# A change to a kernel

A Trainium2 kernel in raw Bass. Each change is traced through the code before it is run; then its result is given, and at the end why.

## The inputs

From the reference program:

~~~python
D_MODEL = 1024
BATCH = 1
SEQ = 512
DEPTH = 2
DEC_BATCH = 8
DEC_SEQ = 1
PAST_LEN = 2048
PAGE_SIZE = 128
N_A_LAYERS = DEPTH // 2
N_B_LAYERS = DEPTH - N_A_LAYERS
D_FF = 2816
HG_HEADS = 8
HG_DK = D_MODEL // HG_HEADS
HG_DV = D_MODEL // HG_HEADS
HG_CHUNK = 64
MLA_HEADS = 8
QK_NOPE = 128
QK_ROPE = 64
V_HEAD = 128
KV_RANK = 256
Q_RANK = 384
ROPE_THETA = 10000.0
Q_BLOCK = 128
EPS = 1e-6
SM_SCALE = (QK_NOPE + QK_ROPE) ** -0.5
kernel_name = 'hgrn2_mla_yoco_macaron_step'
_drawn_inputs = setup_inputs
def setup_inputs(seed: int = 0) -> dict:
    key = jax.random.key(seed)
    ks = iter(jax.random.split(key, 40))
    D = D_MODEL
    n_pages = PAST_LEN // PAGE_SIZE
    n_pool = (DEC_BATCH * n_pages * 5) // 4
    def nrm(shape, scale):
        return scale * jax.random.normal(next(ks), shape, jnp.float32)
    def gain(shape):
        return 1.0 + nrm(shape, 0.02)
    page_table = jax.random.permutation(next(ks), n_pool)[: DEC_BATCH * n_pages]
    page_table = page_table.reshape(DEC_BATCH, n_pages).astype(jnp.int32)
    return {
        'x_prompt': nrm((BATCH, SEQ, D), 1.0),
        'x_sample': nrm((DEC_BATCH, DEC_SEQ, D), 1.0),
        'c_prompt': nrm((BATCH, D), 1.0),
        'c_sample': nrm((DEC_BATCH, D), 1.0),
        'state_hgrn': nrm((N_A_LAYERS, DEC_BATCH, HG_HEADS, HG_DK, HG_DV), 0.5),
        'cache_ckv': nrm((n_pool, PAGE_SIZE, KV_RANK), 1.0),
        'cache_krope': nrm((n_pool, PAGE_SIZE, QK_ROPE), 1.0),
        'page_table': page_table,
        'w_ada': nrm((DEPTH, D, 9 * D), 0.5 * D ** -0.5),
        'b_ada': nrm((DEPTH, 9 * D), 0.02),
        'g_norm': gain((DEPTH, 3, D)),
        'w_ffn_gu': nrm((DEPTH, 2, D, 2 * D_FF), D ** -0.5),
        'w_ffn_down': nrm((DEPTH, 2, D_FF, D), D_FF ** -0.5),
        'hg_w_in': nrm((N_A_LAYERS, D, 4 * D), D ** -0.5),
        'hg_lb': nrm((N_A_LAYERS + 1, D), 0.5),
        'hg_g_out': gain((N_A_LAYERS, D)),
        'hg_w_out': nrm((N_A_LAYERS, D, D), D ** -0.5),
        'kv_w_ada': nrm((D, 2 * D), 0.5 * D ** -0.5),
        'kv_b_ada': nrm((2 * D,), 0.02),
        'kv_g_norm': gain((D,)),
        'kv_w_down': nrm((D, KV_RANK + QK_ROPE), D ** -0.5),
        'kv_g_latent': gain((KV_RANK,)),
        'kv_w_uk': nrm((KV_RANK, MLA_HEADS, QK_NOPE), KV_RANK ** -0.5),
        'kv_w_uv': nrm((KV_RANK, MLA_HEADS, V_HEAD), KV_RANK ** -0.5),
        'q_w_down': nrm((N_B_LAYERS, D, Q_RANK), D ** -0.5),
        'q_g_norm': gain((N_B_LAYERS, Q_RANK)),
        'q_w_up': nrm((N_B_LAYERS, Q_RANK, MLA_HEADS, QK_NOPE + QK_ROPE), Q_RANK ** -0.5),
        'attn_w_out': nrm((N_B_LAYERS, MLA_HEADS * V_HEAD, D), (MLA_HEADS * V_HEAD) ** -0.5),
        'g_final': gain((D,)),
    }
def setup_inputs(seed=0):
    import zlib
    import numpy as np
    out = dict(_drawn_inputs(seed))
    spreads = {}
    factors = {'cache_ckv': 5.157,
     'cache_krope': 8.0,
     'g_norm': 3.114,
     'hg_g_out': 8.0,
     'kv_g_norm': 8.438,
     'kv_g_latent': 8.012,
     'q_g_norm': 8.0,
     'g_final': 2.732,
     'kv_b_ada': 2.759}
    for name, (base, spread) in spreads.items():
        noise = np.random.default_rng([zlib.crc32(name.encode()), seed]).standard_normal(out[name].shape)
        drawn = base * np.exp(spread * noise) if base else spread * noise
        out[name] = __import__('jax').numpy.asarray(drawn.astype(out[name].dtype))
    for name, factor in factors.items():
        out[name] = (out[name] * factor).astype(out[name].dtype)
    return out
~~~

## The kernel

This version passes the check below. Parts that the changes do not touch are left out, as marked.

~~~python
from contextlib import ExitStack, contextmanager
import concourse.bass as bass
from concourse import mybir
F32 = mybir.dt.float32
F32R = mybir.dt.float32r
U32 = mybir.dt.uint32
I32 = mybir.dt.int32
ALU = mybir.AluOpType
ACT = mybir.ActivationFunctionType
AX_X = mybir.AxisListType.X
P = 128
D = 1024
KD = D // P
# ... lines 14 to 16 left out
HT = NT // 2
DFF = 2816
MF = DFF // P
MFA = 12
MFB = MF - MFA
H = 8
KV = 256
RK = KV // P
RQ = 384
QK = RQ // P
ROPE = 64
PAST = 2048
PAGE = 128
NPG = PAST // PAGE
SEQS = 1 + NS
# ... lines 32 to 37 stand in the diff
ADA_L = 9 * D // ADA_W
C_L0, C_KV, C_L1 = 0, 72, 88
# ... lines 40 to 42 left out
NEG = -3.0e38
K_ID, K_ROT, K_CAUS, K_COMB, K_NEW, K_END = 0, 128, 256, 384, 400, 464
ADA_FIRST = 14
ADA_FFN = MF
ADA_TAIL = ADA_L - ADA_FFN - H
SLOTS = 2 * ADA_L + H + 4 * (MF + 16) + 2 * H + 2 + 2 + 12 + 1 + 2 * 4
class Tally:
    def __init__(self):
        self.n, self.per, self.i = {}, {}, None
    def add(self, key, by=1):
        self.n[key] = self.n.get(key, 0) + by
    def at(self, key, extra=0, times=1):
        v = self.n.get(key, 0) * times + extra
        if self.i is not None and self.per.get(key, 0):
            return self.i * (self.per[key] * times) + v
        return v
    @contextmanager
    def loop(self, eng, count, per):
        before = dict(self.n)
        with eng.Fori(0, count) as i:
            self.i, self.per = i, per
            yield i
        self.i = None
        for k in list(self.n):
            step = self.n[k] - before.get(k, 0)
            assert step == per.get(k, 0), (k, step, per.get(k, 0))
            self.n[k] = before.get(k, 0) + count * step
        self.per = {}
def hgrn_events(project):
    t = (lambda a, n: [("tiles", a, n)]) if project else (lambda a, n: [])
    ada = (lambda j: [("ada", j, 0)]) if project else (lambda j: [])
    comb = (lambda j: [("comb", j, 0)]) if project else (lambda j: [])
# ... lines 75 to 83 left out
def build(nc, a, y_prompt, y_sample, st_prompt, st_sample, ckv_prompt, kr_prompt, ckv_sample, kr_sample):
    ctx = ExitStack()
    with ctx:
        at = [(nc.sbuf_base + 63) // 64 * 64]
        def place(name, shape, dt=F32, where=None):
            words = 1
            for s in shape[1:]:
                words *= s
            off = at[0] if where is None else where
            if where is None:
                at[0] += (4 * words + 63) // 64 * 64
            return nc.alloc_sbuf_tensor_at(name, list(shape), dt, offset=off)
        def group(first, *parts):
            out, off = [], first
            for name, shape, dt in parts:
                words = 1
# ... lines 100 to 104 left out
        def sem(name):
            return ctx.enter_context(nc.semaphore(name))
# ... lines 107 to 115 stand in the diff
        amod = place("amod", [P, KD, SEQS])
        gate = place("gate", [P, KD * SEQS])
        sc18 = place("sc18", [P, KD, 2 * SEQS], F32R)
# ... lines 119 to 122 left out
        comb = cst[0:2 * SEQS, K_COMB:K_COMB + SEQS]
# ... lines 124 to 165 left out
        (qz, qc_hi, qc_lo, qn, qrz, qr, kn, vh, ukt), e8 = group(
            ar, ("qz", [P, QK, NT], F32), ("qc_hi", [P, QK, NT], F32R), ("qc_lo", [P, QK, NT], F32R),
            ("qn", [P, 2, NT], F32), ("qrz", [P, NT], F32), ("qr", [P, 2, NT], F32), ("kn", [P, 2, NP], F32),
            ("vh", [P, 4, 2 * P], F32), ("ukt", [P, 2, RK, P], F32))
# ... lines 170 to 183 left out
        ps = ctx.enter_context(nc.psum_tensor("ps", [P, 8, 512], F32))
        pair = [ps[:, 2 * b:2 * b + 2, 0:HT] for b in range(3)]
# ... lines 186 to 191 left out
        landed = [sem(f"weights_landed{r}") for r in range(RAW)]
        hi_done = sem("hi_half_written")
        split_done = sem("lo_half_written")
        slot_used = sem("slot_multiplied")
# ... lines 196 to 205 left out
        chain = sem("vector_step")
# ... lines 207 to 212 left out
        gate_done = sem("gate_chunk_multiplied")
# ... lines 214 to 236 left out
        z_done = sem("latent_chunk_multiplied")
# ... lines 238 to 292 left out
        def _(sp):
            T = Tally()
            def slot(loads):
# ... lines 296 to 304 stand in the diff
                def loads(w):
                    d = w[:, 0:kn * width].rearrange("p (k n) -> p k n", k=kn)
                    return [(d[:, 0:h, :], view[:, k0:k0 + h, bass.ds(col, width)]),
                            (d[:, h:kn, :], view[:, k0 + h:k0 + kn, bass.ds(col, width)])]
                return slot(loads)
            def gate_up(view, m):
                def loads(w):
                    d = w.rearrange("p (k g n) -> p k g n", k=KD, g=2)
                    return [(d[:, :, g, :], view[:, :, g, bass.ds(m * P, P)]) for g in range(2)]
# ... lines 314 to 324 left out
            def ffn(l, j, ada=None):
                for m0, mn, kn in ((0, MFA, MFA // 2), (MFA, MFB, MFB // 2)):
                    if ada is not None:
                        view, first = ada
                        with T.loop(sp, mn // 2, {"slot": 4}) as i:
                            for q in range(2):
                                gate_up(gu_v[l, j], i * 2 + (m0 + q))
                                columns(view, i * (2 * ADA_W) + (first + m0 + q) * ADA_W, ADA_W)
                    else:
                        with T.loop(sp, mn // 4, {"slot": 4}) as i:
                            for q in range(4):
                                gate_up(gu_v[l, j], i * 4 + (m0 + q))
                        for q in range(mn // 4 * 4, mn):
                            gate_up(gu_v[l, j], m0 + q)
                    with T.loop(sp, 2, {"slot": 4}) as i:
                        for q in range(2):
                            for s in range(2):
                                columns(dn_v[l, j], i * 512 + q * 256, 256, m0 + s * kn, kn)
            def hgrn_project(h):
                def loads(w, g0=0):
                    d = w.rearrange("p (k g n) -> p k g n", k=KD, g=2)
                    return [(d[:, :, g, :], hg_v[:, :, g0 + g, bass.ds(h * P, P)]) for g in range(2)]
# ... lines 347 to 368 left out
            for hp in range(4):
                def loads(w, hp=hp):
                    d = w[:, 0:QK * 384].rearrange("p (k n) -> p k n", k=QK)
                    out = []
                    for s in range(2):
                        out.append((d[:, :, s * P:(s + 1) * P], qu_v[:, :, 2 * hp + s, 0:P]))
                        out.append((d[:, :, 256 + s * ROPE:256 + (s + 1) * ROPE], qu_v[:, :, 2 * hp + s, P:P + ROPE]))
                    return out
# ... lines 377 to 401 left out
        def _(pool):
# ... lines 403 to 468 left out
                pool.wait_ge(nat_out[j], 64)
                pool.wait_ge(y_out[j], 32)
# ... lines 471 to 482 stand in the diff
                    pe.matmul(out[:, t, :], wh, xh[:, c], start=start, stop=False)
# ... lines 484 to 495 stand in the diff
            def ada():
# ... lines 497 to 507 stand in the diff
            def ada_comb():
                pe.wait_ge(rows_copied, T.at("ada"))
                if T.n.get("comb", 0) or T.i is not None:
                    pe.wait_ge(mods_added, T.at("comb"))
# ... lines 512 to 529 left out
            def sum_squares(n, out=2):
# ... lines 531 to 535 left out
                    mm.then_inc(stats_done, 1)
                T.add("sq", n)
# ... lines 538 to 546 stand in the diff
                chunk(pair[1], hi, lo, P, hn_hi, hn_lo, KD).then_inc(slot_used, 1)
                if fresh:
                    T.add("hn", KD)
                T.add("up")
                T.add("slot")
            def down(kn):
                with T.loop(pe, 2, {"slot": 4, "res": 4}):
# ... lines 554 to 560 stand in the diff
                                for k in range(kn):
                                    c = slice(m * P, (m + 1) * P)
                                    mm = tile(pair[m], hi[:, k, c], lo[:, k, c], hid_hi[:, s * kn + k, :],
                                              hid_lo[:, s * kn + k, :], s == 0 and k == 0, s == 1 and k == kn - 1)
                                if s == 1 and m == 0:
                                    mm.then_inc(res_done, 1)
                            mm.then_inc(slot_used, 1)
                            T.add("slot")
                        T.add("res", 2)
            def ffn(with_ada):
                for half, mn in ((0, MFA), (1, MFB)):
                    pe.wait_ge(x_upd, T.at("res", 2))
                    by_hand = 2 if with_ada else mn % 4 or 4
                    for m in range(by_hand):
                        hidden(half == 0 and m == 0, with_ada and (half or m))
                        if with_ada:
                            ada()
                    if with_ada:
                        with T.loop(pe, (mn - 2) // 2, {"slot": 4, "up": 2, "ada": 2, "comb": 2}):
                            for q in range(2):
                                hidden(False, True)
                                ada()
                    else:
                        with T.loop(pe, (mn - by_hand) // 4, {"slot": 4, "up": 4}):
                            for q in range(4):
                                hidden()
                    T.add("hid", mn)
                    pe.wait_ge(hid_done, T.at("hid"))
                    down(mn // 2)
                if with_ada:
                    ada_comb()
# ... lines 592 to 601 stand in the diff
                    T.add("slot")
                    T.add("res", 2)
            def hgrn_step(events, q, first):
# ... lines 605 to 610 left out
                for kind, j, n in events:
                    if kind == "tiles":
                        for idx in range(j, j + n):
                            c, k = divmod(idx, KD)
# ... lines 615 to 633 stand in the diff
                            mm = tile(pair[c % 2], hi[:, k, col:col + P], lo[:, k, col:col + P], hn_hi[:, k, :],
                                      hn_lo[:, k, :], k == 0, k == 7)
                            if k == 7:
                                mm.then_inc(slot_used if c % 2 else proj_mid, 1)
# ... lines 638 to 740 left out
            per = {"slot": 8, "ada": 4, "comb": 4, "proj": 2, "att": 30, "att0": 15, "att1": 15, "level": 16, "head": 2}
# ... lines 742 to 747 left out
            out_projection(True)
            sum_squares(KD)
# ... lines 750 to 762 stand in the diff
            pe.wait_ge(z_read, 2)
            sum_squares(RK, 1)
# ... lines 765 to 767 left out
            mm.then_inc(z_done, 1)
# ... lines 769 to 778 left out
            sum_squares(KD)
            ffn(False)
# ... lines 781 to 791 stand in the diff
                T.add("slot")
            pe.wait_ge(z_read, 5)
            sum_squares(QK, 1)
# ... lines 795 to 801 stand in the diff
                if hp:
                    pe.wait_ge(o_read, 2 * hp)
                chunk(pair[1], hi, lo, P, qc_hi, qc_lo, QK).then_inc(q_done, 1)
                pe.wait_ge(q_copied, 6 * hp + 1)
                chunk(pair[0], hi, lo, 2 * P, qc_hi, qc_lo, QK).then_inc(slot_used, 1)
                T.add("slot")
                pe.wait_ge(q_copied, 6 * hp + 3)
                for t in range(2):
# ... lines 810 to 816 stand in the diff
                        pe.matmul(ps[:, s, :], wh, ck_hi[:, r, 0:NP], start=(r == 0), stop=False)
# ... lines 818 to 838 left out
                mm.then_inc(slot_used, 1)
                T.add("slot")
                pe.matmul(ps[0:ROPE, 4 + b, 4 * NS:5 * NS], ident[:, ROPE:P], qr[:, 1, NP:NT], start=True, stop=True
                          ).then_inc(att_done[b], 1)
# ... lines 843 to 849 stand in the diff
                        th, tl = ck_hi[:, r, c * P:(c + 1) * P], ck_lo[:, r, c * P:(c + 1) * P]
                        pe.matmul(o, th, hi[:, r, :], start=(r == 0), stop=False)
                        pe.matmul(o, tl, hi[:, r, :], start=False, stop=False)
                        mm = pe.matmul(o, th, lo[:, r, :], start=False, stop=(r == 1))
                mm.then_inc(slot_used, 1)
# ... lines 855 to 887 left out
            per = {"seq": 2, "seq0": 1, "seq1": 1, "ct": 8}
            with T.loop(pe, NS // 2, per):
                for q in range(2):
# ... lines 891 to 940 left out
                    for r in range(RK):
                        mm = pe.transpose(ps[:, 7, r * H:(r + 1) * H], ol[:, r * P:(r + 1) * P], ident[0:H, 0:H])
                    mm.then_inc(olt_done, 1)
# ... lines 944 to 950 stand in the diff
                for r in range(RK):
                    wh, wl = hi[:, r, h * P:(h + 1) * P], lo[:, r, h * P:(h + 1) * P]
# ... lines 953 to 955 left out
            mm.then_inc(slot_used, 1)
# ... lines 957 to 973 left out
        def _(act):
            T = Tally()
            def split_hi():
# ... lines 977 to 992 stand in the diff
                act.wait_ge(slot_used, T.at("slot", 1))
                if T.n.get("ada", 0):
                    act.wait_ge(comb_done, T.at("ada"))
                act.activation(rows[:], ps[0:2 * SEQS, 6, 0:ADA_W], ACT.Copy).then_inc(rows_copied, 1)
                T.add("slot")
                T.add("ada")
# ... lines 999 to 1008 left out
            def squares(n, source):
                for c in range(n):
                    src = source(c)
                    if T.n.get("sq", 0) + c >= 2:
                        act.wait_ge(stats_done, T.at("sq", c - 1))
                    act.activation(sq[:, c % 2, :], src, ACT.Square).then_inc(sq_done, 1)
# ... lines 1015 to 1019 left out
            def x_chunk(first):
                def source(c):
                    if first:
                        act.wait_ge(x_placed, KD + 1)
                    else:
                        act.wait_ge(x_upd, T.at("res", 3 + c - KD))
# ... lines 1026 to 1038 left out
            def hidden():
                split_hi()
                act.wait_ge(gate_done, T.at("up", 1))
                if T.n.get("up", 0) >= 2:
                    act.wait_ge(up_read, T.at("up"))
                act.activation(two(sg[:, T.n.get("up", 0) % 2, :]), pair[0], ACT.Silu).then_inc(gate_read, 1)
                T.add("up")
                T.add("slot")
            def down(last=False):
                if last:
                    for _ in range(8):
                        split_hi()
                    T.add("slot", 8)
                else:
                    with T.loop(act, 2, {"slot": 4, "split": 4}):
                        for _ in range(4):
                            split_hi()
                            T.add("slot")
            def ffn(with_ada, last=False):
                for half, mn in ((0, MFA), (1, MFB)):
                    by_hand = 2 if with_ada else mn % 4 or 4
                    for m in range(by_hand):
                        hidden()
                        if with_ada:
                            ada()
                    if with_ada:
                        with T.loop(act, (mn - 2) // 2, {"slot": 4, "split": 4, "up": 2, "ada": 2}):
                            for q in range(2):
                                hidden()
                                ada()
                    else:
                        with T.loop(act, (mn - by_hand) // 4, {"slot": 4, "split": 4, "up": 4}):
                            for q in range(4):
                                hidden()
                    down(last and half == 1)
                T.add("res", 2 * KD)
            def out_projection():
                for _ in range(4):
                    split_hi()
                    T.add("slot")
                T.add("res", KD)
            def hgrn_step(events, q, h):
# ... lines 1081 to 1085 left out
                for kind, j, n in events:
                    if kind == "tiles":
                        if j % 16 == 0:
                            split_hi()
                        for c in range(4):
                            if not j < 8 * (c + 1) <= j + n:
                                continue
                            if c == 0:
                                act.wait_ge(proj_mid, T.at("proj", 1, 2))
                                act.activation(two(sgq[:]), pair[0], ACT.Sigmoid).then_inc(act_part, 1)
                            elif c == 1:
                                act.wait_ge(slot_used, T.at("slot", 1))
                                act.activation(two(s1[:]), pair[1], ACT.Sigmoid)
                                act.activation(two(s2[:]), pair[1], ACT.Sigmoid, scale=-1.0).then_inc(f_read, 1)
                                T.add("slot")
                            elif c == 2:
                                act.wait_ge(proj_mid, T.at("proj", 2, 2))
                                act.activation(two(vv[:, 1 - q, :]), pair[0], ACT.Copy).then_inc(i_read, 1)
# ... lines 1104 to 1110 left out
                    elif kind == "vt":
                        src, done, count, read = att()
                        act.wait_ge(done, count)
                        act.activation(vn[:].rearrange("p c k -> p (c k)"), src, ACT.Copy).then_inc(read, 1)
                    elif kind == "kt":
                        src, done, count, read = att()
                        act.wait_ge(done, count)
                        act.activation(kn_n[:].rearrange("p c k -> p (c k)"), src, ACT.Copy).then_inc(read, 1)
                    elif kind == "outer":
                        src, done, count, read = att()
# ... lines 1121 to 1126 left out
                    elif kind == "out":
                        src, done, count, read = att()
                        act.wait_ge(done, count)
                        act.activation(og[:, bass.ds(h, 1), 0:NP], src.unsqueeze(1), ACT.Copy).then_inc(read, 1)
                    elif kind == "outs":
                        src, done, count, read = att()
# ... lines 1133 to 1160 left out
                T.add("hnd", H)
            act.sem_inc(gate_read, 1)
# ... lines 1163 to 1169 stand in the diff
            act.activation(bias[:, 0:C_L1], ps[:, 5, 128:128 + C_L1], ACT.Copy).then_inc(start_c, 1)
            act.activation(bias[:, C_L1:NMOD], ps[:, 5, 256:256 + NMOD - C_L1], ACT.Copy).then_inc(start_c, 1)
# ... lines 1172 to 1180 left out
            per = {"slot": 8, "split": 8, "ada": 4, "proj": 2, "att": 30, "att0": 15, "att1": 15, "head": 2}
# ... lines 1182 to 1192 left out
            act.wait_ge(z_done, 1)
            act.activation(two(z[:, 0, :]), pair[0], ACT.Copy).then_inc(z_read, 1)
            act.wait_ge(slot_used, T.at("slot", 1))
            act.activation(two(z[:, 1, :]), pair[1], ACT.Copy).then_inc(z_read, 1)
# ... lines 1197 to 1204 left out
            for t in range(5):
# ... lines 1206 to 1209 left out
                dst = nat[:, t % 2, :] if t < 4 else ckn[:]
# ... lines 1211 to 1232 left out
            for hp in range(4):
# ... lines 1234 to 1248 left out
                src, done, count, read = att()
# ... lines 1250 to 1259 left out
                for u in range(9):
                    if u < 8:
                        w = 8 * hp + u
                        n = (u % 4 + 1) * P
                        src, done, count, read = att()
# ... lines 1265 to 1273 left out
            per = {"seq": 2, "ct": 8}
            with T.loop(act, NS // 2, per):
                for q in range(2):
                    def copy_pages(g):
                        b = 4 * (g % 2)
                        act.wait_ge(ct_t, T.at("ct", g + 1))
                        act.activation(cts[g % 2][:, 0:2, :], ps[:, b:b + 2, :], ACT.Copy).then_inc(ct_copied_a, 1)
# ... lines 1281 to 1297 left out
                    act.activation(pts[:, 0:NPG, :].rearrange("p a h -> p (a h)"), ps[:, 7, 0:NPG * H], ACT.Copy)
                    act.activation(pts[0:NS, NPG, :], ps[0:NS, 7, NPG * H:(NPG + 1) * H], ACT.Copy).then_inc(pts_copied, 1)
                    T.add("seq")
            T.add("slot")
            out_projection()
            norm(C_L1 + 48)
            ffn(False, True)
            squares(KD, x_chunk(False))
            take_root(KD)
            for w in range(10):
                t, half = divmod(w, 2)
                act.wait_ge(y_t, w + 1)
                if t in (2, 3) and half == 0:
                    act.wait_ge(y_out[t % 2], 16)
                n = P if t < 4 else NS
                dst = ynat[:, t % 2, half * 512:(half + 1) * 512] if t < 4 else yns[:, half * 512:(half + 1) * 512]
                act.activation(dst, ps[0:n, 4 + w % 4, :], ACT.Copy).then_inc(y_copied, 1)
        @block.vector
        def _(dve):
            T = Tally()
            def link(ins):
                ins.then_inc(chain, 1)
                T.add("chain")
                dve.wait_ge(chain, T.at("chain"))
            def split_lo():
# ... lines 1323 to 1333 stand in the diff
                dve.tensor_tensor(mods[:, bass.ds(col, 2), :], ps[:, 7, 0:2 * SEQS].rearrange("p (c s) -> p c s", c=2),
                                  bias[:, bass.ds(col, 2)].unsqueeze(2).broadcast_to([P, 2, SEQS]), ALU.add
                                  ).then_inc(mods_added, 1)
                T.add("comb")
            def ada(col):
                split_lo()
                T.add("slot")
                add_mods(col)
# ... lines 1342 to 1356 left out
            def norm(base, gain, gate_base, factor):
                dve.wait_ge(mods_added, T.at("comb"))
# ... lines 1359 to 1383 left out
            def hidden(m, col=None):
                split_lo()
                if col is not None:
                    add_mods(col)
                dve.wait_ge(slot_used, T.at("slot", 1))
                dve.wait_ge(gate_read, T.at("up", 2))
                if T.n.get("up", 0):
                    dve.wait_ge(hid_done, T.at("up"))
                dve.tensor_tensor(two(hf[:]), pair[1], two(sg[:, T.n.get("up", 0) % 2, :]), ALU.mult).then_inc(up_read, 1)
                dve.wait_ge(up_read, T.at("up", 2))
                split_act(hf[:].unsqueeze(1), hid_hi[:, bass.ds(m, 1), :], hid_lo[:, bass.ds(m, 1), :], hid_done)
                T.add("up")
                T.add("slot")
            def residual(c, m):
                if m == 0:
                    dve.wait_ge(res_done, T.at("res", 1))
                else:
                    dve.wait_ge(slot_used, T.at("slot", 1))
                xc = x[:, bass.ds(c, 1), :]
                g0 = gate[:, bass.ds(c * SEQS, 1)]
                link(dve.tensor_tensor(t9[:, m, 0:NS], pair[m][:, 1, HT - NS:HT], gate[:, bass.ds(c * SEQS + 1, NS)],
                                       ALU.mult))
                for lo, hi, t in ((0, HT, 0), (HT, NP, 1)):
                    dve.scalar_tensor_tensor(xc[:, :, lo:hi], pair[m][:, t, 0:hi - lo].unsqueeze(1), g0,
                                             xc[:, :, lo:hi], ALU.mult, ALU.add)
                dve.tensor_tensor(xc[:, :, NP:NT], xc[:, :, NP:NT], t9[:, m, 0:NS].unsqueeze(1), ALU.add
                                  ).then_inc(x_upd, 1)
            def down(last=False):
                def body(i):
                    for q in range(2):
                        split_lo()
                        T.add("slot")
                        split_lo()
                        for m in range(2):
                            residual(i * 4 + (2 * q + m), m)
                        T.add("slot")
                        T.add("res")
                if last:
                    for i in range(2):
                        body(i)
                else:
                    with T.loop(dve, 2, {"slot": 4, "split": 4, "res": 2, "chain": 4}) as i:
                        body(i)
            def ffn(col=None, last=False):
                done = 0
                for half, mn in ((0, MFA), (1, MFB)):
                    by_hand = 2 if col is not None else mn % 4 or 4
                    for m in range(by_hand):
                        if col is not None:
                            pending = col + 2 * (done - 1) if done else None
                            hidden(m, pending)
                            split_lo()
                            T.add("slot")
                            done += 1
                        else:
                            hidden(m)
                    if col is not None:
                        with T.loop(dve, (mn - 2) // 2, {"slot": 4, "split": 4, "up": 2, "comb": 2, "chain": 2}) as i:
                            for q in range(2):
                                hidden(i * 2 + (2 + q), i * 4 + (col + 2 * (done - 1 + q)))
                                split_lo()
                                T.add("slot")
                        done += mn - 2
                    else:
                        with T.loop(dve, (mn - by_hand) // 4, {"slot": 4, "split": 4, "up": 4, "chain": 4}) as i:
                            for q in range(4):
                                hidden(i * 4 + (by_hand + q))
                    down(last and half == 1)
                if col is not None:
                    add_mods(col + 2 * (done - 1))
            def out_projection():
                for s in range(4):
                    split_lo()
# ... lines 1457 to 1460 left out
            def hgrn_step(events, q, h, hnext, ada_cols):
# ... lines 1462 to 1466 left out
                for kind, j, n in events:
                    if kind == "tiles":
                        if j % 16 == 0:
                            split_lo()
                        for c in range(4):
                            if not j < 8 * (c + 1) <= j + n:
                                continue
                            if c == 0:
                                dve.wait_ge(act_part, T.at("proj", 1, 2))
                                dve.tensor_tensor(two(qs[:, 1 - q, :]), pair[0], two(sgq[:]), ALU.mult).then_inc(q_read, 1)
# ... lines 1477 to 1493 left out
                    elif kind == "level":
                        src, done, count, read = att()
# ... lines 1496 to 1516 left out
                    elif kind == "state":
                        src, done, count, read = att()
# ... lines 1519 to 1529 left out
                    elif kind == "outer":
                        src, done, count, read = att()
# ... lines 1532 to 1571 left out
            dve.sem_inc(ss_done, 1)
            dve.sem_inc(ct_copied_d, 2)
# ... lines 1574 to 1580 stand in the diff
            scv = scf[:]
            link(dve.tensor_copy(sc18[:, :, 0:SEQS], scv))
            dve.tensor_tensor(sc18[:, :, SEQS:], scv, sc18[:, :, 0:SEQS], ALU.subtract).then_inc(sc_done, 1)
# ... lines 1584 to 1598 left out
            per = {"slot": 8, "split": 8, "comb": 4, "proj": 2, "att": 30, "att0": 15, "att1": 15, "head": 2,
# ... lines 1600 to 1644 left out
            for hp in range(4):
# ... lines 1646 to 1660 left out
                src, done, count, read = att()
# ... lines 1662 to 1669 left out
                for u in range(9):
                    if u < 8:
                        w = 8 * hp + u
                        t = u % 4
                        src, done, count, read = att()
# ... lines 1675 to 1697 left out
            per = {"seq": 2, "ct": 8, "chain": 8}
            with T.loop(dve, NS // 2, per) as i:
                for q in range(2):
# ... lines 1701 to 1703 left out
                    dve.tensor_copy(qsamp[0:ROPE, q, RK, :].unsqueeze(1), qrs[:, bass.ds(seq, 1), :]).then_inc(qs_ready, 1)
# ... lines 1705 to 1725 left out
            dve.wait_ge(slot_used, T.at("slot", 1))
            T.add("slot")
            heads = ps[:, 0, 0:H * NS].rearrange("p (h s) -> p h s", h=H)
            link(dve.tensor_copy(hn_hi[:, :, NP:NT], heads))
            dve.tensor_tensor(hn_lo[:, :, NP:NT], heads, hn_hi[:, :, NP:NT], ALU.subtract).then_inc(os_split, 1)
            out_projection()
            norm(C_L1 + 48, V_NORM + 40, C_L1 + 64, 0.5)
            ffn(last=True)
            dve.wait_ge(root_done, T.at("root", 1))
            link(dve.reciprocal(rstd[:], root[:]))
            for c in range(KD):
                dve.scalar_tensor_tensor(yt[:, c, :], x[:, c, :], vec[:, V_FINAL + c:V_FINAL + c + 1], rstd[:],
                                         ALU.mult, ALU.mult).then_inc(y_done, 1)
# ... lines 1739 to 1744 left out
def _tables():
# ... lines 1746 to 1748 left out
    half = ROPE // 2
# ... lines 1750 to 1784 left out
~~~

## The check

Each version is built for the chip and then run in the instruction-level simulator with its race detector on. The run must end, and the outputs must be finite and agree with the reference within bounds. A version can fail by a data race, a semaphore race, a deadlock, NaN or inf, wrong values, a read of memory that it has not written, or a refusal by the build. The simulator fills memory that was never written with NaN and refuses most reads of bytes that still belong to an earlier tile.

## Change 1, to the kernel above

~~~diff
--- before.py
+++ after.py
@@ -32,6 +32,7 @@
 EPS = 1e-6
 SM_SCALE = (P + ROPE) ** -0.5
 RAW = 4
+AHEAD = 2
 SLOT = 2048
 LAND = 64
 ADA_W = 256
@@ -107,9 +108,9 @@
         x = place("x", [P, KD, NT])
         hn_hi = place("hn_hi", [P, KD, NT], F32R)
         hn_lo = place("hn_lo", [P, KD, NT], F32R)
-        raw = place("raw", [P, RAW, SLOT])
-        w_hi = place("w_hi", [P, 2, SLOT], F32R)
-        w_lo = place("w_lo", [P, 2, SLOT], F32R)
+        raw = [place(f"raw{r}", [P, SLOT]) for r in range(RAW)]
+        w_lo = [place(f"w_lo{r}", [P, SLOT], F32R, at[0] - 4 * SLOT * (RAW - r)) for r in range(RAW)]
+        w_hi = place("w_hi", [P, RAW, SLOT], F32R)
         mods = place("mods", [P, NMOD, SEQS])
         bias = place("bias", [P, NMOD])
         vec = place("vec", [P, NVEC])
@@ -296,9 +297,9 @@
                 k = T.n.get("slot", 0)
                 r = k % RAW
                 if k >= RAW:
-                    sp.wait_ge(split_done, T.at("slot", 2 - 2 * RAW, 2))
-                for dst, src in loads(raw[:, r, :]):
-                    sp.dma_start(dst, src).then_inc(landed[r], LAND // len(loads(raw[:, r, :])))
+                    sp.wait_ge(slot_used, T.at("slot", 1 - RAW))
+                for dst, src in loads(raw[r][:]):
+                    sp.dma_start(dst, src).then_inc(landed[r], LAND // len(loads(raw[r][:])))
                 T.add("slot")
             def columns(view, col, width, k0=0, kn=KD):
                 h = (kn + 1) // 2
@@ -471,12 +472,12 @@
         @block.tensor
         def _(pe):
             T = Tally()
-            def halves(n=2):
-                pe.wait_ge(split_done, T.at("slot", n, 2))
+            def split():
+                pe.wait_ge(split_done, T.at("slot", 1))
             def slabs(kn, width):
-                b = T.n.get("slot", 0) % 2
+                b = T.n.get("slot", 0) % RAW
                 return (w_hi[:, b, 0:kn * width].rearrange("p (k n) -> p k n", k=kn),
-                        w_lo[:, b, 0:kn * width].rearrange("p (k n) -> p k n", k=kn))
+                        w_lo[b][:, 0:kn * width].rearrange("p (k n) -> p k n", k=kn))
             def tile(out, wh, wl, xh, xl, start, stop):
                 for t in range(2):
                     c = slice(t * HT, (t + 1) * HT)
@@ -484,12 +485,10 @@
                     pe.matmul(out[:, t, :], wh, xl[:, c], start=False, stop=False)
                     mm = pe.matmul(out[:, t, :], wl, xh[:, c], start=False, stop=stop)
                 return mm
-            def chunk(out, hi, lo, col, xh, xl, kn, fresh=False, two_halves=False):
+            def chunk(out, hi, lo, col, xh, xl, kn, fresh=False):
                 for k in range(kn):
                     if fresh:
                         pe.wait_ge(hn_done, T.at("hn", k + 1))
-                    if two_halves and k == 4:
-                        halves(2)
                     mm = tile(out, hi[:, k, col:col + P], lo[:, k, col:col + P], xh[:, k, :], xl[:, k, :],
                               k == 0, k == kn - 1)
                 return mm
@@ -497,11 +496,10 @@
                 hi, lo = slabs(KD, ADA_W)
                 if T.n.get("ada", 0) or T.i is not None:
                     pe.wait_ge(rows_copied, T.at("ada"))
-                for half in range(2):
-                    halves(1 + half)
-                    for k in range(4 * half, 4 * half + 4):
-                        pe.matmul(ps[0:18, 6, 0:ADA_W], sc18[:, k, :], hi[:, k, :], start=(k == 0), stop=False)
-                        mm = pe.matmul(ps[0:18, 6, 0:ADA_W], sc18[:, k, :], lo[:, k, :], start=False, stop=(k == 7))
+                split()
+                for k in range(KD):
+                    pe.matmul(ps[0:18, 6, 0:ADA_W], sc18[:, k, :], hi[:, k, :], start=(k == 0), stop=False)
+                    mm = pe.matmul(ps[0:18, 6, 0:ADA_W], sc18[:, k, :], lo[:, k, :], start=False, stop=(k == 7))
                 mm.then_inc(slot_used, 1)
                 T.add("slot")
                 T.add("ada")
@@ -538,9 +536,9 @@
                 T.add("root")
             def hidden(fresh=False, combine=False):
                 hi, lo = slabs(KD, 2 * P)
-                halves(1)
+                split()
                 pe.wait_ge(gate_read, T.at("up", 1))
-                chunk(pair[0], hi, lo, 0, hn_hi, hn_lo, KD, fresh, True).then_inc(gate_done, 1)
+                chunk(pair[0], hi, lo, 0, hn_hi, hn_lo, KD, fresh).then_inc(gate_done, 1)
                 if combine:
                     ada_comb()
                 pe.wait_ge(up_read, T.at("up", 1))
@@ -554,7 +552,7 @@
                     for q in range(2):
                         for s in range(2):
                             hi, lo = slabs(kn, 256)
-                            halves()
+                            split()
                             for m in range(2):
                                 if s == 0:
                                     pe.wait_ge(x_upd, T.at("res", m + 1))
@@ -592,10 +590,10 @@
             def out_projection(fresh):
                 for s in range(4):
                     hi, lo = slabs(KD, 256)
-                    halves(1)
+                    split()
                     for m in range(2):
                         pe.wait_ge(x_upd, T.at("res", m + 1))
-                        mm = chunk(pair[m], hi, lo, m * P, hn_hi, hn_lo, KD, fresh and s == 0 and m == 0, m == 0)
+                        mm = chunk(pair[m], hi, lo, m * P, hn_hi, hn_lo, KD, fresh and s == 0 and m == 0)
                         mm.then_inc(slot_used if m else res_done, 1)
                         if fresh and s == 0 and m == 0:
                             T.add("hn", KD)
@@ -615,19 +613,17 @@
                             hi, lo = slabs(KD, 2 * P)
                             if k == 0:
                                 if c == 0:
-                                    halves(1)
+                                    split()
                                     if not first:
                                         pe.wait_ge(i_read, T.at("proj"))
                                 elif c == 1:
                                     if not first:
                                         pe.wait_ge(g_read, T.at("proj"))
                                 elif c == 2:
-                                    halves(1)
+                                    split()
                                     pe.wait_ge(q_read, T.at("proj", 1))
                                 else:
                                     pe.wait_ge(f_read, T.at("proj", 1))
-                            if k == 4 and c % 2 == 0:
-                                halves(2)
                             if first and c == 0:
                                 pe.wait_ge(hn_done, T.at("hn", k + 1))
                             col = (c % 2) * P
@@ -750,13 +746,13 @@
             ffn(True)
             sum_squares(KD)
             hi, lo = slabs(KD, 256)
-            halves(1)
+            split()
             for m in range(2):
-                chunk(pair[m], hi, lo, m * P, hn_hi, hn_lo, KD, m == 0, m == 0).then_inc(slot_used if m else z_done, 1)
+                chunk(pair[m], hi, lo, m * P, hn_hi, hn_lo, KD, m == 0).then_inc(slot_used if m else z_done, 1)
             T.add("hn", KD)
             T.add("slot")
             hi, lo = slabs(KD, P)
-            halves()
+            split()
             pe.wait_ge(z_read, 1)
             chunk(pair[0], hi, lo, 0, hn_hi, hn_lo, KD).then_inc(slot_used, 1)
             T.add("slot")
@@ -781,11 +777,11 @@
             sum_squares(KD)
             for s, n in ((0, 2), (1, 1)):
                 hi, lo = slabs(KD, 256 if s == 0 else P)
-                halves(1 if s == 0 else 2)
+                split()
                 for m in range(n):
                     if s:
                         pe.wait_ge(z_read, 4)
-                    mm = chunk(pair[m], hi, lo, m * P, hn_hi, hn_lo, KD, s == 0 and m == 0, s == 0 and m == 0)
+                    mm = chunk(pair[m], hi, lo, m * P, hn_hi, hn_lo, KD, s == 0 and m == 0)
                     mm.then_inc(slot_used if m == n - 1 else z_done, 1)
                     if s == 0 and m == 0:
                         T.add("hn", KD)
@@ -795,7 +791,7 @@
             pe.wait_ge(lat_done, 2)
             for hp in range(4):
                 hi, lo = slabs(QK, 384)
-                halves()
+                split()
                 if hp:
                     pe.wait_ge(o_read, 2 * hp - 1)
                 chunk(pair[0], hi, lo, 0, qc_hi, qc_lo, QK).then_inc(q_done, 1)
@@ -810,7 +806,7 @@
                     mm = pe.matmul(pair[1][:, t, :], rot, qrz[:, t * HT:(t + 1) * HT], start=True, stop=True)
                 mm.then_inc(q_done, 1)
                 hi, lo = slabs(RK, 256)
-                halves()
+                split()
                 for s in range(2):
                     for r in range(RK):
                         wh, wl = hi[:, r, s * P:(s + 1) * P], lo[:, r, s * P:(s + 1) * P]
@@ -843,7 +839,7 @@
                 T.add("att")
                 T.add(f"att{b}")
                 hi, lo = slabs(RK, 256)
-                halves()
+                split()
                 for c in range(4):
                     o = ps[:, 2 + c // 2, (c % 2) * 256:(c % 2) * 256 + 256]
                     for r in range(RK):
@@ -944,7 +940,7 @@
                     T.add("seq")
                     T.add(f"seq{q}")
             pe.wait_ge(olsplit, 1)
-            halves()
+            split()
             hi, lo = slabs(RK, D)
             for h in range(H):
                 o = ps[:, 0, h * NS:(h + 1) * NS]
@@ -977,16 +973,12 @@
                 k = T.n.get("split", 0)
                 if k == SLOTS:
                     return
-                r, b = k % RAW, k % 2
+                r = k % RAW
                 turns = LAND * (k // RAW + 1)
                 if T.i is not None:
                     turns = T.i * (LAND * T.per["split"] // RAW) + turns
                 act.wait_ge(landed[r], turns)
-                if k >= 2:
-                    act.wait_ge(slot_used, T.at("split", -1))
-                for half in range(2):
-                    c = slice(half * SLOT // 2, (half + 1) * SLOT // 2)
-                    act.activation(w_hi[:, b, c], raw[:, r, c], ACT.Copy).then_inc(hi_done, 1)
+                act.activation(w_hi[:, r, :], raw[r][:], ACT.Copy).then_inc(hi_done, 1)
                 T.add("split")
             def ada():
                 split_hi()
@@ -1163,7 +1155,8 @@
             act.sem_inc(ct_copied_a, 2)
             for j in range(2):
                 act.sem_inc(att_read[j], 1)
-            split_hi()
+            for _ in range(AHEAD):
+                split_hi()
             act.wait_ge(start_t, 1)
             act.activation(scf[:].rearrange("p k s -> p (k s)"), ps[:, 4, 0:KD * SEQS], ACT.Silu).then_inc(start_c, 1)
             act.activation(vec[:], ps[:, 5, 0:NVEC], ACT.Copy).then_inc(start_c, 1)
@@ -1323,11 +1316,9 @@
                 k = T.n.get("split", 0)
                 if k == SLOTS:
                     return
-                r, b = k % RAW, k % 2
-                for half in range(2):
-                    c = slice(half * SLOT // 2, (half + 1) * SLOT // 2)
-                    dve.wait_ge(hi_done, T.at("split", half + 1, 2))
-                    dve.tensor_tensor(w_lo[:, b, c], raw[:, r, c], w_hi[:, b, c], ALU.subtract).then_inc(split_done, 1)
+                r = k % RAW
+                dve.wait_ge(hi_done, T.at("split", 1))
+                dve.tensor_tensor(w_lo[r][:], raw[r][:], w_hi[:, r, :], ALU.subtract).then_inc(split_done, 1)
                 T.add("split")
             def add_mods(col):
                 dve.wait_ge(comb_done, T.at("comb", 1))
@@ -1574,7 +1565,8 @@
             dve.sem_inc(ols_done, 1)
             dve.memset(ones[:], 1.0)
             dve.memset(eps[:], EPS)
-            split_lo()
+            for _ in range(AHEAD):
+                split_lo()
             dve.wait_ge(s_in, 16 * 13)
             dve.tensor_copy(ident_r[:], ident)
             dve.wait_ge(start_c, 1)
~~~

### Trace

Step 1, the hunks in order.
- Constants: `AHEAD = 2`.
- Placement: `raw` becomes four tensors, `w_lo` four F32R tensors at computed offsets, `w_hi` goes from 2 to `RAW` buffers.
- SP `slot`: the refill gate moves from `split_done` to `slot_used`; destinations become `raw[r][:]`.
- PE: `halves` becomes `split`, a wait on `split_done` of slot+1; `slabs` indexes by `% RAW`; `chunk` loses `two_halves`.
- PE `ada`: one wait, eight k steps into bank 6.
- PE `hidden`, `down`, `out_projection`, the projection tiles, kv, q-down, the three hp slots and the last uv slot: the calls are renamed.
- ACT `split_hi`: one copy of 2048 words, one `hi_done`; the `slot_used` wait goes.
- ACT start: two `split_hi`.
- DVE `split_lo`: one subtract, in place; DVE start: two `split_lo`.

Step 2, placement. Each `raw{r}` is 4·2048 = 8192 bytes, a multiple of 64. With B the start of raw0, `at[0]` ends at B+32768. `at[0] - 4 * SLOT * (RAW - r)` gives B for r=0, B+8192 for r=1, B+24576 for r=3. So `w_lo[r]` lies exactly on `raw[r]`. `place` with `where` does not advance `at[0]`. `w_hi` is now 32768 bytes. Old total: 32768+16384+16384 = 65536. New: 32768+32768 = 65536. Later tensors keep their addresses and no space question arises.

Step 3, is the in-place subtract right? `dve.tensor_tensor(w_lo[r][:], raw[r][:], w_hi[:, r, :], ALU.subtract)` has output and first input at the same address, same step and 4-byte elements, so each element is read before its own position is written. The Trainium skill's overlap hazard concerns 2×_2P, where a second port writes a half-offset stream; it says `tensor_tensor` has no 2-port mode, and fp32 runs at 1×. The overlap is exact as well. Values are raw minus hi, as before. Both SBUF inputs start at partition 0. The output is still written as F32R, so PE still receives an engine-written F32R operand.

Step 4, does ACT read `raw[r]` before DVE overwrites it? `split_hi` increments `hi_done` on its one copy; DVE waits `T.at("split", 1)`, that is k+1. For k=0 it waits 1; for k=5 it waits 6. Only the full copy raises the count, so ACT's read has completed. Data arrival reaches DVE through ACT's `landed[r]` wait and then `hi_done`.

Step 5, is the DMA refill ordered after every reader? For slot k SP waits `T.at("slot", 1 - RAW)` = k-3. At k=4 that is 1: slot 0 multiplied. At k=7 it is 4: slot 3. In a loop the value is i·per + k-3, with SP's printed loops at 4 slots per trip, so r stays fixed per code position. `slot_used` rises once a slot: in `ada`, at the end of `hidden`, once per slab in `down`, on m=1 in `out_projection`, on odd c in the tiles, and on a matmul that is, or comes after, the slot's last read for the others. The skill states that matmuls complete in program order, so the increment on the last one covers all reads of `w_hi[r]` and `w_lo[r]`. PE itself waited `split_done` ≥ k+1 for that slot, so DVE's write and ACT's read of those bytes are behind it too.

Step 6, the removed wait `act.wait_ge(slot_used, T.at("split", -1))`. It guarded a two-deep `w_hi`. With four buffers, the write for slot k reuses slot k-4's. ACT waits `landed[r]` for slot k, turns 64·(k//4+1). For k=4, r=0: 128, and the second 64 can only come from DMAs issued after `slot_used` ≥ 1. The guard therefore arrives through SP and the DMA. Each `landed[r]` has only one slot in flight, since the next DMA into r needs the previous one consumed, so no partial increments of two slots mix.

Step 7, short slots. `down` with kn=5 fills 1280 of 2048 words, but ACT copies all of `raw[r][:]`. Are the other 768 words written? The first four slots are ada columns, 8·256 = 2048 words by the start-up structure visible in `ADA_FIRST`; SP's exact first lines are left out. Later tails hold an older DVE lo half: finite, and PE reads only `0:kn*width`. That old DVE write precedes ACT's read by the chain of step 5, and DVE's `raw` read follows through `hi_done`.

Step 8, counts on PE. `split` waits slot+1 and DVE gives one per slot. Slot 0 waits 1, slot 9 waits 10. In `down`, a loop of 4 slots, trip 1 adds 4 and b repeats. The loop in `ffn` adds 4, the head loop 8; all are multiples of 4, so `% RAW` agrees with ACT and DVE. All slot kinds in `SLOTS` appear in hunks: ada columns, hidden, down, tiles, kv 2, q-down 2, hp 12, uv 1, out-projection. Any loop over the initial ada slots on PE is left out.

Step 9, does `AHEAD = 2` deadlock? At its position for slot s, ACT now splits s+2, whose DMA needs slot s-2 multiplied. The old code needed slot s-1 multiplied at the same position, which is stricter. At the start, slots 0 to 3 load without a wait, so two splits need no PE work. DVE's `split_lo` for s+2 needs ACT at position s, as before. SP now waits for PE rather than for DVE, but PE's slot k-4 depends only on earlier positions of ACT and DVE. SP's other DMAs between slots are left out.

Step 10, the end. In the last `down`, the splits run out two early: `if k == SLOTS: return` ends both engines' calls, in straight-line code because `last` avoids the loop. The last looped splits finish near SLOTS-6, so the loop assertions still count 4 a trip.

Step 11, were orders held by accident? PE past slot s now implies ACT and DVE at position s-2 rather than s-1. `hidden` keeps `gate_read` and `up_read`; `down` and `out_projection` keep `x_upd`; ada keeps `rows_copied`; kv and q keep `z_read`, `o_read` and `q_copied`. For bank 6, PE waits `rows_copied` before the first write of each `ada` after the first one. In the projection tiles the s1/s2 reuse is a head later, at least two slots away; its DVE reads are left out. No printed access loses its guard.

Step 12, weighing. No fault follows from the printed lines. The riskiest new access is the DMA into `raw[r]` while PE might still read `w_lo[r]` in the same bytes; `sp.wait_ge(slot_used, T.at("slot", 1 - RAW))` closes it. What remains is unseen SP order and unseen attention waits. The forecast is that it passes.

Verdict before the run: it passes the check (chance of passing: 83 in 100).

### Result

The version read memory that it had not written, or went out of bounds.

~~~text
RuntimeError: Attempt to read data for sbuf tensor raw2_54 (id: 11) accessed memory that's potentially conflicting with
  - w_lo2_58 (line 96, 
~~~

## Trying a fix

The message, cut after its second name, says that a read of raw2 meets bytes that belong to w_lo2. `split_hi` and `split_lo` read all 2048 words of `raw[r]`, but a short slot loads fewer: `columns` with kn=6 and width 256 writes 1536. The tail was last written by DVE as w_lo2, the separate tensor that the change laid over raw2. Likely the first short slot is 14 + 24 = 38, and 38 % 4 is 2. Step 7 weighed only whether the tail is finite. A repair must have raw written over the whole slot before the split. Doing it in `slot` also covers the 1152-word hp slots, the 1024-word ones and the left-out ones. With four loads and a tail, `LAND` must allow five increments of 16.

~~~diff
--- before.py
+++ after.py
@@ -35,5 +35,5 @@
 AHEAD = 2
 SLOT = 2048
-LAND = 64
+LAND = 80
 ADA_W = 256
 ADA_L = 9 * D // ADA_W
@@ -299,6 +299,16 @@
                 if k >= RAW:
                     sp.wait_ge(slot_used, T.at("slot", 1 - RAW))
-                for dst, src in loads(raw[r][:]):
-                    sp.dma_start(dst, src).then_inc(landed[r], LAND // len(loads(raw[r][:])))
+                parts = list(loads(raw[r][:]))
+                used = 0
+                for dst, src in parts:
+                    words = 1
+                    for s in dst.shape[1:]:
+                        words *= s
+                    used += words
+                if used < SLOT:
+                    parts.append((raw[r][:, used:SLOT], gu_v[0, 0][:, 0, 0, 0:SLOT - used]))
+                for n, (dst, src) in enumerate(parts):
+                    by = 16 if n < len(parts) - 1 else LAND - 16 * (len(parts) - 1)
+                    sp.dma_start(dst, src).then_inc(landed[r], by)
                 T.add("slot")
             def columns(view, col, width, k0=0, kn=KD):
~~~

Every refill now writes all 2048 words of `raw[r]` after the `slot_used` wait, so neither split reads bytes owned by `w_lo[r]`. Each slot still adds exactly `LAND`, now 80, and ACT's `turns` follows it. No space is added; the longest likely tail, 1536 words, fits a 2816-word row of `gu_v`. Risks are left-out loads that do not pack from word 0, a left-out use of 64, increments of 48 or 64, and an order hidden behind this fault. Passing is more likely than not. Chance of passing: 76 in 100.

The patched version passed the check.

The patched version passed and was not run on a chip. It ends the refused read at the cost of a further transfer per short slot. By the printed code it serves only the check: it puts other values into tail words whose split halves PE never reads, so no product changes. "Must have raw written" is too strong: both splits could be limited to the loaded width. Step 7 did not weigh "only" finiteness; it also weighed order and PE's reads. Packing from word 0 in left-out loads and the layout of `gu_v` were guesses.

## Why change 1 failed

The rule comes from the check's own text: most reads of bytes that still belong to an earlier tile are refused. Before change 1 `raw` shared no bytes with `w_lo`, so a short slot's tail held only an older load. By the code only the checker objects to the failing version: the tail is ordered by semaphores, finite, and PE reads only `0:kn*width`. A chip was not run.

The trace in hindsight. Step 7 went wrong. It stood on the exact place and asked whether the unloaded words were written, then closed with "Later tails hold an older DVE lo half: finite". Finiteness, order and PE's narrower reads were taken as enough, while the check's stated refusal of bytes that belong to an earlier tile was not applied, although step 2 had established that the two tensors share their addresses. Step 12's "No fault follows from the printed lines" falls with step 7; it named the refill against PE's reads as the riskiest access, which was ordered correctly.

Step 10's "near SLOTS-6" holds: the last looped `hidden` stands at slot SLOTS-9 and splits slot SLOTS-7, which brings the count of splits to SLOTS-6.

To carry over. When two named tensors are laid on the same bytes, ask for every byte that a read covers under which name it was last written. A short load followed by a full-width read meets the other tensor's bytes wherever that tensor wrote the tail last, and this check refuses most such reads, those of both splits here among them, even when those bytes are finite, ordered and never used.
